# A change to a kernel

A Trainium2 kernel in Tile. Each change is traced through the code before it is run; then its result is given, and at the end why.

## The inputs

From the reference program:

~~~python
D_MODEL = 1024
BATCH = 1
SEQ = 256
DEPTH = 1
HEAD_DIM = 64
N_MOBA_HEADS = 8
N_FOX_HEADS = 8
MOBA_WIDTH = N_MOBA_HEADS * HEAD_DIM
FOX_WIDTH = N_FOX_HEADS * HEAD_DIM
MOBA_BLOCK = 256
MOBA_TOPK = 3
Q_CHUNK = 128
ROPE_THETA = 500000.0
ROPE_DIM = HEAD_DIM // 4
D_FF = 11 * D_MODEL // 4
CONV_WIDTH = 3
NORM_EPS = 1e-6
N_BRANCH = 2
NEG_INF = -1e30
IN_SPLITS = (MOBA_WIDTH, MOBA_WIDTH, MOBA_WIDTH, FOX_WIDTH, FOX_WIDTH, FOX_WIDTH, N_FOX_HEADS, N_BRANCH * D_MODEL)
IN_COLS = sum(IN_SPLITS)
kernel_name = "hybrid_moba_fox_gated_convffn"
_drawn_inputs = setup_inputs
def setup_inputs(seed: int = 0) -> dict:
    key = jax.random.key(seed)
    ks = jax.random.split(key, 18)
    f32 = jnp.float32
    def nrm(k, shape, scale):
        return jax.random.normal(k, shape, f32) * scale
    def gain(k, shape):
        return 1.0 + 0.02 * jax.random.normal(k, shape, f32)
    return {
        "x": nrm(ks[0], (BATCH, SEQ, D_MODEL), 1.0),
        "attn_norm_g": gain(ks[1], (DEPTH, D_MODEL)),
        "w_in": nrm(ks[2], (DEPTH, D_MODEL, IN_COLS), D_MODEL ** -0.5),
        "b_forget": nrm(ks[3], (DEPTH, N_FOX_HEADS), 0.1),
        "b_gate": nrm(ks[4], (DEPTH, N_BRANCH, D_MODEL), 0.1),
        "moba_q_norm_g": gain(ks[5], (DEPTH, HEAD_DIM)),
        "moba_k_norm_g": gain(ks[6], (DEPTH, HEAD_DIM)),
        "fox_q_norm_g": gain(ks[7], (DEPTH, HEAD_DIM)),
        "fox_k_norm_g": gain(ks[8], (DEPTH, HEAD_DIM)),
        "w_branch_moba": nrm(ks[9], (DEPTH, MOBA_WIDTH, D_MODEL), MOBA_WIDTH ** -0.5),
        "w_branch_fox": nrm(ks[10], (DEPTH, FOX_WIDTH, D_MODEL), FOX_WIDTH ** -0.5),
        "w_out": nrm(ks[11], (DEPTH, D_MODEL, D_MODEL), D_MODEL ** -0.5),
        "ffn_norm_g": gain(ks[12], (DEPTH, D_MODEL)),
        "w_ffn_up": nrm(ks[13], (DEPTH, D_MODEL, 2 * D_FF), D_MODEL ** -0.5),
        "ffn_conv_w": nrm(ks[14], (DEPTH, CONV_WIDTH, D_FF), CONV_WIDTH ** -0.5),
        "ffn_conv_b": nrm(ks[15], (DEPTH, D_FF), 0.02),
        "w_ffn_down": nrm(ks[16], (DEPTH, D_FF, D_MODEL), D_FF ** -0.5),
    }
def setup_inputs(seed=0):
    import zlib
    import numpy as np
    out = dict(_drawn_inputs(seed))
    spreads = {}
    factors = {'attn_norm_g': 4.832,
     'b_forget': 3.153,
     'b_gate': 3.687,
     'moba_q_norm_g': 8.0,
     'moba_k_norm_g': 8.0,
     'fox_q_norm_g': 8.0,
     'fox_k_norm_g': 8.0,
     'ffn_norm_g': 4.056,
     'ffn_conv_b': 5.646}
    for name, (base, spread) in spreads.items():
        noise = np.random.default_rng([zlib.crc32(name.encode()), seed]).standard_normal(out[name].shape)
        drawn = base * np.exp(spread * noise) if base else spread * noise
        out[name] = __import__('jax').numpy.asarray(drawn.astype(out[name].dtype))
    for name, factor in factors.items():
        out[name] = (out[name] * factor).astype(out[name].dtype)
    return out
~~~

## The kernel

This version passes the check below.

~~~python
from contextlib import ExitStack
import numpy as np
import concourse.bass as bass
import concourse.tile as tile
from concourse import mybir
from concourse._compat import with_exitstack
F32 = mybir.dt.float32
F32R = mybir.dt.float32r
BF16 = mybir.dt.bfloat16
AF = mybir.ActivationFunctionType
ALU = mybir.AluOpType
AX = mybir.AxisListType
PSUM = bass.MemoryType.PSUM
DRAM = bass.MemoryType.DRAM
P = 128
S = 256
NT = 2
D = 1024
KT = D // P
HD = 64
NH = 8
W4 = 512
DFF = 2816
NF = DFF // P
EPS = 1e-6
BIG = 1e30
HALF = 8
RB, HB, AHEAD = 3, 6, 5
NWARM = 9
SOON = 45
GAPS = (160, 96)
HX = S + 8
HEADW = HX + 2 * W4
C_G2, C_BG, C_CW, C_CB, C_QG, C_BF, C_GR = 0, 8, 24, 90, 112, 116, 124
C_END = 156
@with_exitstack
def decoder_block(ctx, tc, a, out):
    nc = tc.nc
    sb = ctx.enter_context(tc.tile_pool(name="sb", bufs=1))
    ps = ctx.enter_context(tc.tile_pool(name="ps", bufs=1, space=PSUM))
    dr = ctx.enter_context(tc.tile_pool(name="dr", bufs=1, space=DRAM))
    ctx.enter_context(tc.manual_schedule(engines={mybir.EngineType.PE}))
    def T(shape, tag, bufs=1, dt=F32):
        return sb.tile(shape, dt, tag=tag, bufs=bufs, name=tag)
    def bank():
        return ps.tile([P, 512], F32, tag="bank", bufs=8, name="bank")
    def gap(tag, n):
        nc.gpsimd.memset(T([P, n // 4], tag), 0.0)
    def T16(n, tag, dt=F32R):
        t = T([P, n * S + 64], tag, 1, dt)
        return t[:, 4:4 + n * S].rearrange("p (k t) -> p k t", k=n)
    gap("gap0", GAPS[0])
    for tag in ("whi", "wlo"):
        T([P, 1088], tag, HB, F32R)
    gap("gap1", GAPS[1])
    for tag in ("xh", "xl", "oh", "ol"):
        T16(KT, tag)
    for tag in ("qT", "kT", "aT"):
        T16(4, tag)
    nc.scalar.preload_act_table_set("natural_log_exp_and_others")
    chunks = [("qkv", m, h) for m in range(4) for h in range(2)]
    chunks += [("wg", c) for c in range(KT)]
    chunks += [("wb", c) for c in range(4)]
    chunks += [("wo", c) for c in range(4)]
    for j in range(NF // 2):
        chunks += [("wu", 2 * j), ("wu", 2 * j + 1)]
        if j > 0:
            chunks.append(("wd", j - 1))
    chunks.append(("wd", NF // 2 - 1))
    units = [(("head", k), 0) for k in range(KT)] + [(c, h) for c in chunks for h in range(2)]
    pos = {u: i for i, u in enumerate(units)}
    split = {}
    loads = {}
    rs_done = []
    state = {"next": 0, "raw": None}
    def after(i, j):
        tc.add_manual_dep(i.ins, j.ins.name, mybir.DependencyInfo(mybir.DependencyClass.NoSync, mybir.DependencyReason.DATA), reason="order")
    def load(upto):
        while state["next"] <= min(upto, len(units) - 1):
            c, h = units[state["next"]]
            if c[0] == "head":
                k = c[1]
                if k < 2:
                    raw = gates[:, 4 * k:4 * k + 4].rearrange("p a b t -> p (a b t)")
                    for s0, s1 in ((0, HX + W4), (HX + W4, HEADW)):
                        loads[c] = nc.sync.dma_start(raw[:, s0:s1], a["head"][k][:, s0:s1])
                    x, g, raw = raw[:, 0:S], raw[:, S:S + 1], raw[:, HX:HEADW]
                    nc.gpsimd.tensor_copy(xT[:, k], x)
                else:
                    if k % 2 == 0:
                        state["raw"] = T([P, 2048], "raw", RB)
                    raw = state["raw"][:, k % 2 * 1024:(k % 2 + 1) * 1024]
                    x, g = xT[:, k], g1[:, k:k + 1]
                    nc.sync.dma_start(x, a["head"][k][:, 0:S])
                    loads[c] = nc.sync.dma_start(raw, a["head"][k][:, HX:HEADW])
                xlo = split_x(k, x, g)
                at, n = 44, 2 if k < 2 else 1
            else:
                at, n = 44 if c[0] == "qkv" else 0, 1
                if h == 0:
                    src = a[c[0]]
                    for j in c[1:]:
                        src = src[j]
                    state["raw"] = T([P, 2048], "raw", RB)
                    loads[c] = nc.sync.dma_start(state["raw"], src)
                raw = state["raw"][:, h * 1024:(h + 1) * 1024]
            hi = T([P, 1088], "whi", HB, F32R)[:, at:at + 1024]
            lo = T([P, 1088], "wlo", HB, F32R)[:, at:at + 1024]
            w = 1024 // n
            for j in range(n):
                s = slice(j * w, (j + 1) * w)
                i = nc.scalar.activation(hi[:, s], raw[:, s], AF.Copy)
                d = nc.vector.tensor_tensor(lo[:, s], raw[:, s], hi[:, s].bitcast(F32), op=ALU.subtract)
                if (c, h) == (("qkv", 0, 1), 0):
                    after(i, rs_done[0])
                    after(d, rs_done[1])
                if c[0] == "head" and j == 0:
                    after(d, xlo)
            if c[0] == "head":
                square_x(k, x, i)
            split[c, h] = (hi, lo)
            state["next"] += 1
    def use(c, h):
        load(min(pos[c, h] + AHEAD, KT + 1) if c[0] == "head" else pos[c, h] + AHEAD)
        return split.pop((c, h))
    gates = T([P, KT, 2, S], "gates")
    sm = T([P, C_END], "sm")
    g1 = T([P, KT], "g1")
    nc.scalar.dma_start(g1, a["g1"])
    def col(c, n=1):
        return sm[:, c:c + n]
    xT = T([P, KT, S], "xT")
    xh = T16(KT, "xh")
    xl = T16(KT, "xl")
    xss = T([P, 2, S], "xss")
    xsq = []
    def split_x(k, x, g):
        if k < 2:
            nc.vector.tensor_scalar_mul(xh[:, k], x, g)
        else:
            nc.scalar.activation(xh[:, k], x, AF.Copy, scale=g)
        return nc.vector.scalar_tensor_tensor(xl[:, k], x, g, xh[:, k].bitcast(F32), op0=ALU.mult, op1=ALU.subtract)
    def square_x(k, x, i):
        sq = T([P, 512], "sq", 2)[:, 0:S]
        after(nc.scalar.activation(sq, x, AF.Square), i)
        if k == 1:
            nc.gpsimd.tensor_tensor(xss[:, 1], xsq[0], sq, op=ALU.add)
        elif k > 1:
            nc.gpsimd.tensor_tensor(xss[:, k % 2], xss[:, (k + 1) % 2], sq, op=ALU.add)
        xsq.append(sq)
    warm = nc.const_aps.tensor(1.0, (P, 512), BF16)
    wp = bank()
    for j in range(NWARM):
        nc.tensor.matmul(wp, warm[:, 0:P], warm, start=True, stop=True)
    load(5)
    ones1 = T([P, 1], "ones1")
    nc.vector.memset(ones1, 1.0)
    cst = T([P, 840], "cst")
    ident = cst[:, 0:128]
    tri = cst[:, 128:256]
    ones = cst[:, 256:384]
    mask3 = cst[:, 384:768]
    cos2 = cst[:, 768:832].rearrange("p (t c) -> p t c", t=NT)
    sel = cst[:, 832:840]
    wfr = T([P, KT, NH], "wfr")
    wfg = T([P, KT, 32], "wfg")
    nc.gpsimd.memset(wfg, 0.0)
    gq = T([P, 2], "gq")
    def tables():
        for t, n in ((sm, "smalls"), (cst, "consts"), (wfr, "wf")):
            after(nc.sync.dma_start(t, a[n]), loads["head", KT - 1])
        nc.vector.tensor_scalar_mul(gq, sm[:, C_QG:C_QG + 4:2], -HD ** -0.5)
        nc.vector.tensor_tensor(wfg[:, :, 0:NH], wfr, g1[:, :, None].to_broadcast([P, KT, NH]), op=ALU.mult)
    def rsqrt_mean(dst, ss, n, shape, tag, bufs=2):
        w = T([P, 3] + shape, tag, bufs)
        v, y, t = w[:, 0], w[:, 1], w[:, 2]
        nc.vector.tensor_scalar(v, ss, 1.0 / n, EPS, op0=ALU.mult, op1=ALU.add)
        i = nc.scalar.activation(t, v, AF.Ln), nc.scalar.activation(y, t, AF.Exp, scale=-0.5)
        nc.vector.scalar_tensor_tensor(t, v, -0.5, y, op0=ALU.mult, op1=ALU.mult)
        nc.vector.tensor_tensor(t, t, y, op=ALU.mult)
        d = nc.vector.scalar_tensor_tensor(dst, t, 1.5, y, op0=ALU.add, op1=ALU.mult)
        return i + (d,)
    rs = T([P, NT], "rs")
    rope = []
    def norm1():
        ssp = bank()
        for t in range(NT):
            nc.tensor.matmul(ssp[:, t:t + 1], xss[:, 1, t * P:(t + 1) * P], ones1, start=True, stop=True)
        rs_done.extend(rsqrt_mean(rs, ssp[:, 0:NT], D, [NT], "rsv")[1:])
        for i in range(2):
            gr = sm[:, C_GR + 16 * i:C_GR + 16 * (i + 1)][:, None, :].to_broadcast([P, NT, 16])
            rc = T([P, NT, 16], f"rc{i}")
            rsn = T([P, NT, 16], f"rsn{i}")
            nc.vector.tensor_tensor(rc, cos2[:, :, 0:16], gr, op=ALU.mult)
            nc.vector.tensor_tensor(rsn, cos2[:, :, 16:32], gr, op=ALU.mult)
            rope.append((rc, rsn))
    V = T([P, NT, 2 * W4], "V")
    def project_qk(k, pts):
        wh, wl = use(("head", k), 0)
        for m, pt in enumerate(pts):
            rh, rl = wh[:, m * W4:(m + 1) * W4], wl[:, m * W4:(m + 1) * W4]
            for i, (lhs, rhs) in enumerate(((xh, rh), (xl, rh), (xh, rl))):
                for t in range(NT):
                    nc.tensor.matmul(pt[t], lhs[:, k, t * P:(t + 1) * P], rhs, start=(k == 0 and i == 0), stop=(k == KT - 1 and i == 2))
    def project(m, pt, h):
        for hh in range(2):
            wh, wl = use(("qkv", m - 2, h), hh)
            for k2 in range(2):
                k = 4 * h + 2 * hh + k2
                rh, rl = wh[:, k2 * 512:(k2 + 1) * 512], wl[:, k2 * 512:(k2 + 1) * 512]
                for i, (lhs, rhs) in enumerate(((xh, rh), (xl, rh), (xh, rl))):
                    for t in range(NT):
                        nc.tensor.matmul(pt[t], lhs[:, k, t * P:(t + 1) * P], rhs, start=(k == 0 and i == 0), stop=(k == KT - 1 and i == 2))
    def finish_v(pt, m):
        for t in range(NT):
            nc.scalar.activation(V[:, t, m * W4:(m + 1) * W4], pt[t], AF.Copy, scale=rs[:, t:t + 1])
    def finish_qk(br, pts):
        n = len(pts)
        ss = T([P, 2, NT, NH], "ss", 2)[:, 0:n]
        for m, (isk, pt) in enumerate(pts):
            for t in range(NT):
                sq = T([P, W4], "sq", 2)
                nc.scalar.activation(sq, pt[t], AF.Square, scale=rs[:, t:t + 1])
                nc.vector.tensor_reduce(ss[:, m, t], sq.rearrange("p (h d) -> p h d", h=NH), axis=AX.X, op=ALU.add)
        f = T([P, 2, NT, NH], "qf", 2)[:, 0:n]
        rsqrt_mean(f.rearrange("p m t h -> p (m t h)"), ss.rearrange("p m t h -> p (m t h)"), HD, [n * NT * NH], "qfv")
        nc.vector.tensor_tensor(f, f, rs[:, None, :, None].to_broadcast([P, n, NT, NH]), op=ALU.mult)
        qns = []
        for m, (isk, pt) in enumerate(pts):
            qn = T([P, NT, NH, HD], "qn", 2)
            qns.append(qn)
            for t in range(NT):
                nc.vector.tensor_tensor(qn[:, t], pt[t].rearrange("p (h d) -> p h d", h=NH),
                                        f[:, m, t, :, None].to_broadcast([P, NH, HD]), op=ALU.mult)
            if br == 0:
                rc, rsn = rope[isk]
                p1 = T([P, NT, NH, 16], "p1", 1)
                p2 = T([P, NT, NH, 16], "p2", 1)
                x16 = qn[:, :, :, 0:16]
                nc.vector.tensor_tensor(p1, x16, rc[:, :, None, :].to_broadcast([P, NT, NH, 16]), op=ALU.mult)
                nc.vector.tensor_tensor(p2, x16, rsn[:, :, None, :].to_broadcast([P, NT, NH, 16]), op=ALU.mult)
                nc.vector.tensor_tensor(qn[:, :, :, 0:8], p1[:, :, :, 0:8], p2[:, :, :, 8:16], op=ALU.add)
                nc.vector.tensor_tensor(qn[:, :, :, 8:16], p1[:, :, :, 8:16], p2[:, :, :, 0:8], op=ALU.add)
        return qns
    qT = T16(4, "qT", F32)
    kT = T16(4, "kT", F32)
    halves = (slice(0, HD), slice(HD, P))
    def turn_qk(qn, br, isk):
        g = col(C_QG + 2 * br + 1) if isk else gq[:, br:br + 1]
        tp = banks()
        for t in range(NT):
            for b in range(4):
                for h, r in enumerate(halves):
                    src = qn[r, t, 2 * b:2 * b + 2].rearrange("p h d -> p (h d)")
                    nc.tensor.transpose(tp[h][:, (4 * t + b) * HD:(4 * t + b + 1) * HD], src, ident[r, r])
        dst = (kT if isk else qT).rearrange("p b (t h c) -> p h t b c", t=NT, h=2)
        for h in range(2):
            src = tp[h].rearrange("p (t b c) -> p t b c", t=NT, b=4)
            nc.scalar.activation(dst[:, h], src, AF.Copy, scale=g)
    rsB = T([P, S], "rsB")
    bias = T([P, NH, 384], "bias")
    cc = T([P, NT, NH], "cc")
    fg = {}
    def forget_a():
        fp = bank()
        for k in range(KT):
            r = slice(32 * (k % 4), 32 * (k % 4 + 1))
            nc.tensor.matmul(fp[r, :S], wfg[:, k], xT[:, k], start=(k < 4), stop=(k >= 4))
        rp = fp[:, S:]
        for t in range(NT):
            nc.tensor.matmul(rp[:, t * P:(t + 1) * P], rs[:, t:t + 1].to_broadcast([P, P]), ident, start=True, stop=True)
        fs = gates[:, 0, 0]
        nc.vector.tensor_copy(fs, fp[:, :S])
        nc.vector.tensor_copy(rsB, rp)
        fg["fs"] = fs
    def row(i):
        return gates[:NH, i // 2, i % 2]
    def forget_b():
        ft = bank()[:NH, 0:S]
        nc.tensor.matmul(ft, sel, fg["fs"], start=True, stop=True)
        nc.vector.tensor_tensor(row(1), ft, rsB[:NH], op=ALU.mult)
    def forget_chain():
        bf = col(C_BF)[:NH]
        z, az, e, u, l, d, r = (row(i) for i in range(1, 8))
        nc.scalar.activation(az, z, AF.Abs, bias=bf)
        nc.scalar.activation(e, az, AF.Exp, scale=-1.0)
        nc.vector.tensor_scalar_add(u, e, 1.0)
        nc.scalar.activation(l, u, AF.Ln)
        nc.scalar.activation(r, l, AF.Exp, scale=-1.0)
        nc.vector.scalar_tensor_tensor(d, u, -1.0, e, op0=ALU.add, op1=ALU.subtract)
        nc.gpsimd.tensor_tensor(d, d, r, op=ALU.mult)
        nc.gpsimd.tensor_tensor(l, l, d, op=ALU.subtract)
        nc.vector.tensor_scalar(z, z, bf, 0.0, op0=ALU.add, op1=ALU.min)
        nc.gpsimd.tensor_tensor(z, z, l, op=ALU.subtract)
        cT = T([NH, S], "cT")
        nc.vector.tensor_tensor_scan(cT, nc.const_aps.tensor(1.0, (NH, S), F32), z, 0.0, ALU.mult, ALU.add)
        cd = dr.tile([NH, S], F32, name="cd")
        nc.gpsimd.dma_start(cd, cT)
        cB = gates[:, 4:].rearrange("p a b t -> p (a b) t")
        nc.gpsimd.dma_start(cB, bass.AP(tensor=cd.tensor, offset=cd.offset, ap=[[0, P], [S, NH], [1, S]]))
        fg.update(cT=cT, cB=cB)
    def forget_c():
        cp = bank()[:, 0:16]
        for t in range(NT):
            nc.tensor.transpose(cp[:, t * NH:(t + 1) * NH], fg["cT"][:, t * P:(t + 1) * P], ident[:NH, :NH])
        nc.vector.tensor_copy(cc, cp.rearrange("p (t h) -> p t h", t=NT))
    def forget_bias():
        for j, (kb, t) in enumerate([(0, 0), (0, 1), (1, 1)]):
            dst = bias[:, :, j * P:(j + 1) * P]
            nc.vector.tensor_tensor(dst, fg["cB"][:, :, kb * P:(kb + 1) * P], cc[:, t, :, None].to_broadcast([P, NH, P]), op=ALU.subtract)
            if j != 1:
                nc.vector.tensor_tensor(dst, dst, mask3[:, None, 0:128].to_broadcast([P, NH, P]), op=ALU.add)
    oh = T16(KT, "oh")
    ol = T16(KT, "ol")
    probs = {}
    last_exp = []
    def scores(br, pairs):
        if len(pairs) == 2:
            sps = [banks() for _ in pairs]
            at = [((0, 0), (0, P)), ((1, 0), (1, P))]
        else:
            sps = [banks() for _ in range(3)]
            at = [((0, 0), (0, P)), ((0, 3 * P), (1, 0)), ((2, 0), (1, S)), ((2, P), (2, S))]
        def piece(n, t, j):
            b, o = at[n][t]
            return sps[b][j][:, o:o + (t + 1) * P]
        for t in range(NT):
            ts, us = slice(t * P, (t + 1) * P), slice(0, (t + 1) * P)
            for n, pair in enumerate(pairs):
                for j, r in enumerate(halves):
                    nc.tensor.matmul(piece(n, t, j), qT[r, pair, ts], kT[r, pair, us], start=True, stop=True)
        for n, pair in enumerate(pairs):
            softmax(br, pair, [[piece(n, t, j) for t in range(NT)] for j in range(2)])
    def softmax(br, pair, sps):
        s = T([P, 2, 384], "s", 4)
        nm = T([P, 2, 2], "nm", 4)
        l = T([P, 2, 2], "l", 4)
        for j in range(2):
            h = 2 * pair + j
            sp = sps[j]
            for i, c in enumerate((slice(0, 128), slice(128, 384))):
                nc.vector.tensor_tensor_reduce(s[:, j, c], sp[i], mask3[:, c] if br == 0 else bias[:, h, c],
                                               scale=1.0, scalar=3e38, op0=ALU.add, op1=ALU.min, accum_out=nm[:, j, i:i + 1])
            for i, c in enumerate((slice(0, 128), slice(128, 384))):
                last_exp[:] = [nc.scalar.activation(s[:, j, c], s[:, j, c], AF.Exp, scale=-1.0, bias=nm[:, j, i:i + 1], accum_out=l[:, j, i:i + 1])]
        r = T([P, 2, 2], "r", 4)
        nc.vector.reciprocal(r, l)
        for j in range(2):
            for i, c in enumerate((slice(0, 128), slice(128, 384))):
                nc.vector.tensor_scalar_mul(s[:, j, c], s[:, j, c], r[:, j, i:i + 1])
        probs[br, pair] = s
    def turn(br):
        pT = T([P, 4, 2, 384], "pT")
        tps = [banks() for _ in range(3)]
        for g in range(24):
            pair, j, b = g // 6, g // 3 % 2, g % 3
            s = probs[br, pair]
            for h, r in enumerate(halves):
                nc.tensor.transpose(tps[g // 8][h][:, g % 8 * HD:(g % 8 + 1) * HD], s[r, j, b * P:(b + 1) * P], ident[r, r])
        dst = pT.rearrange("p q j (b h c) -> p h (q j b) c", b=3, h=2)
        for i in range(3):
            for h in range(2):
                nc.scalar.activation(dst[:, h, 8 * i:8 * i + 8], tps[i][h].rearrange("p (g c) -> p g c", g=8), AF.Copy)
        for pair in range(4):
            probs[br, pair] = pT[:, pair]
    def values(br):
        for pp in range(2):
            op = bank()
            for i, c in enumerate((slice(0, 256), slice(256, 384))):
                for q in range(2):
                    pair = 2 * pp + q
                    for j, r in enumerate(halves):
                        vc = br * W4 + (2 * pair + j) * HD
                        nc.tensor.matmul(op[r, q * S + i * P:(q + 1) * S], V[:, i, vc:vc + HD], probs[br, pair][:, j, c],
                                         start=(i == 0 and q == 0), stop=(i == 1 and q == 1))
            b = slice(4 * br + 2 * pp, 4 * br + 2 * pp + 2)
            o2 = op.rearrange("p (b t) -> p b t", b=2)
            nc.scalar.activation(oh[:, b], o2, AF.Copy)
            nc.vector.tensor_tensor(ol[:, b], o2, oh[:, b].bitcast(F32), op=ALU.subtract)
    def twin(kind, c, dst, mh, ml, late=False, between=None):
        for h in range(2):
            wh, wl = use((kind, c), h)
            turns = [(i, k4) for k4 in range(4) for i in range(2)] if late and h else [(i, k4) for i in range(2) for k4 in range(4)]
            for i, k4 in turns:
                o = dst[:, i * S:(i + 1) * S]
                k = 4 * h + k4
                w = slice(k4 * 256 + i * P, k4 * 256 + (i + 1) * P)
                nc.tensor.matmul(o, wh[:, w], mh[:, k], start=(k == 0 and i == 0), stop=False)
                nc.tensor.matmul(o, wh[:, w], ml[:, k], start=False, stop=False)
                nc.tensor.matmul(o, wl[:, w], mh[:, k], start=False, stop=(k == KT - 1 and i == 1))
            if h == 0 and between:
                between()
    def gate(c):
        gp = bank()
        twin("wg", c, gp, xh, xl)
        nc.vector.tensor_tensor(gates[:, c], gp.rearrange("p (b t) -> p b t", b=2), rsB[:, None, :].to_broadcast([P, 2, S]), op=ALU.mult)
    def gate_sigmoid(c):
        for br in range(2):
            i = nc.scalar.activation(gates[:, c, br], gates[:, c, br], AF.Sigmoid, bias=col(C_BG + br * KT + c))
            after(i, last_exp[0])
        return i
    def soon():
        return tc.high_priority(offset=SOON)
    def banks():
        return [bank() for _ in range(NT)]
    pq, pk, pv = banks(), banks(), banks()
    for k in range(KT):
        project_qk(k, (pq, pk))
        if k == 2:
            tables()
    with soon():
        norm1()
        qn, kn = finish_qk(0, ((0, pq), (1, pk)))
    project(2, pv, 0)
    project(2, pv, 1)
    finish_v(pv, 0)
    pq, pk, pv = banks(), banks(), banks()
    project(3, pq, 0)
    project(3, pq, 1)
    turn_qk(qn, 0, 0)
    with soon():
        forget_a()
    turn_qk(kn, 0, 1)
    with soon():
        qn, = finish_qk(1, ((0, pq),))
    project(4, pk, 0)
    with soon():
        forget_b()
        scores(0, (0, 1))
    forget_chain()
    project(4, pk, 1)
    with soon():
        kn, = finish_qk(1, ((1, pk),))
        scores(0, (2, 3))
    project(5, pv, 0)
    project(5, pv, 1)
    finish_v(pv, 1)
    gate(0)
    with soon():
        forget_c()
        forget_bias()
    turn(0)
    gate(1)
    values(0)
    turn_qk(qn, 1, 0)
    turn_qk(kn, 1, 1)
    gate(2)
    with soon():
        scores(1, (0, 1, 2, 3))
    gate(3)
    gate(4)
    gate(5)
    gate(6)
    turn(1)
    gate(7)
    values(1)
    sig = [gate_sigmoid(c) for c in range(KT)]
    tables = [nc.scalar.preload_act_table_set("natural_log_exp_and_others")]
    for i in sig:
        after(tables[0], i)
    mh = T16(KT, "xh")
    ml = T16(KT, "xl")
    for c in range(4):
        bp = banks()
        for br in range(2):
            wh, wl = use(("wb", c), br)
            for j in range(2):
                o = bp[j][:, br * S:(br + 1) * S]
                for k in range(4):
                    w = slice(k * 256 + j * P, k * 256 + (j + 1) * P)
                    nc.tensor.matmul(o, wh[:, w], oh[:, 4 * br + k], start=(k == 0), stop=False)
                    nc.tensor.matmul(o, wh[:, w], ol[:, 4 * br + k], start=False, stop=False)
                    nc.tensor.matmul(o, wl[:, w], oh[:, 4 * br + k], start=False, stop=(k == 3))
        for j in range(2):
            b = 2 * c + j
            m2 = T([P, 2, S], "sq", 2)
            nc.vector.tensor_tensor(m2, bp[j].rearrange("p (b t) -> p b t", b=2), gates[:, b], op=ALU.mult)
            nc.vector.tensor_tensor(m2[:, 0], m2[:, 0], m2[:, 1], op=ALU.add)
            nc.scalar.activation(mh[:, b], m2[:, 0], AF.Copy)
            nc.vector.tensor_tensor(ml[:, b], m2[:, 0], mh[:, b].bitcast(F32), op=ALU.subtract)
    hh = T16(KT, "oh")
    hl = T16(KT, "ol")
    acc = [bank() for _ in range(4)]
    x1 = xT
    sqs = T([P, S], "sqs")
    for c in range(4):
        for h in range(2):
            wh, wl = use(("wo", c), h)
            j = 2 * (c % 2) + h
            for i in range(2):
                o = acc[j][:, i * S:(i + 1) * S]
                for k4 in range(4):
                    k = 4 * (c // 2) + k4
                    w = slice(k4 * 256 + i * P, k4 * 256 + (i + 1) * P)
                    nc.tensor.matmul(o, wh[:, w], mh[:, k], start=(k == 0 and i == 0), stop=False)
                    nc.tensor.matmul(o, wh[:, w], ml[:, k], start=False, stop=False)
                    nc.tensor.matmul(o, wl[:, w], mh[:, k], start=False, stop=(k == KT - 1 and i == 1))
            if c >= 2:
                xx = x1[:, 2 * j:2 * j + 2]
                nc.vector.tensor_tensor(xx, acc[j].rearrange("p (b t) -> p b t", b=2), xx, op=ALU.add)
                for b in (2 * j, 2 * j + 1):
                    g = col(C_G2 + b)
                    nc.scalar.activation(hh[:, b], x1[:, b], AF.Copy, scale=g)
                    nc.vector.scalar_tensor_tensor(hl[:, b], x1[:, b], g, hh[:, b].bitcast(F32), op0=ALU.mult, op1=ALU.subtract)
                sq = T([P, 2, S], "sq", 2)
                nc.scalar.activation(sq, xx, AF.Square)
                if j == 0:
                    nc.gpsimd.tensor_tensor(sqs, sq[:, 0], sq[:, 1], op=ALU.add)
                else:
                    nc.gpsimd.tensor_tensor(sqs, sqs, sq[:, 0], op=ALU.add)
                    nc.gpsimd.tensor_tensor(sqs, sqs, sq[:, 1], op=ALU.add)
    sp = bank()
    rs2 = T([P, S], "rs2")
    acts = {}
    def up(f):
        up_ = bank()
        twin("wu", f, up_, hh, hl, f == 0, norm2 if f == 1 else None)
        return up_
    def norm2():
        nc.tensor.matmul(sp[:, 0:S], ones, sqs, start=True, stop=True)
        i = rsqrt_mean(rs2, sp[:, 0:S], D, [S], "s", 4)
        after(i[0], tables[0])
        tables.append(nc.scalar.preload_act_table_set("silu_and_others"))
        after(tables[1], i[1])
    def finish_up(f, up_):
        ev = T([P, 2, S], "sq", 2)
        nc.vector.tensor_tensor(ev, up_.rearrange("p (b t) -> p b t", b=2), rs2[:, None, :].to_broadcast([P, 2, S]), op=ALU.mult)
        u, g = ev[:, 0], ev[:, 1]
        w = T([P, 3, S], "s", 4)
        cv, sl, av = w[:, 0], w[:, 1], w[:, 2]
        nc.scalar.activation(cv, g, AF.Identity, scale=col(C_CW + 2 * NF + f), bias=col(C_CB + f))
        nc.vector.scalar_tensor_tensor(cv[:, 1:], g[:, 0:S - 1], col(C_CW + NF + f), cv[:, 1:], op0=ALU.mult, op1=ALU.add)
        nc.vector.scalar_tensor_tensor(cv[:, 2:], g[:, 0:S - 2], col(C_CW + f), cv[:, 2:], op0=ALU.mult, op1=ALU.add)
        i = nc.scalar.activation(sl, cv, AF.Silu)
        if f < 2:
            after(i, tables[1])
        nc.vector.tensor_tensor(av, u, sl, op=ALU.mult)
        if f % 2 == 0:
            acts[f // 2] = T16(4, ("qT", "kT", "aT")[f // 2 % 3])
        ah, al = acts[f // 2][:, f % 2], acts[f // 2][:, 2 + f % 2]
        nc.scalar.activation(ah, av, AF.Copy)
        nc.vector.tensor_tensor(al, av, ah.bitcast(F32), op=ALU.subtract)
    acc = [bank() for _ in range(5)]
    yy = T([P, KT, S], "gates")
    def down(p):
        ac = acts.pop(p)
        last = p == NF // 2 - 1
        w2 = [use(("wd", p), h) for h in range(2)]
        order = [(h, d) for d in ((0, 1), (2, 3), (4, 5), (6,), (7,)) for h in range(2)] if last else [(h, (d,)) for h in range(2) for d in range(KT)]
        for h, ds in order:
            wh, wl = w2[h]
            ah, al = ac[:, h], ac[:, 2 + h]
            for d in ds:
                b = 4 if d == 7 else d // 2
                c = d % 2 if d < 6 else 0
                o = acc[b][:, c * S:(c + 1) * S]
                w = slice(d * P, (d + 1) * P)
                nc.tensor.matmul(o, wh[:, w], ah, start=(p == 0 and h == 0 and c == 0), stop=False)
                nc.tensor.matmul(o, wh[:, w], al, start=False, stop=False)
                nc.tensor.matmul(o, wl[:, w], ah, start=False, stop=(last and h == 1 and d == ds[-1]))
            if last and h == 1:
                n = len(ds)
                y = yy[:, ds[0]:ds[0] + n]
                nc.vector.tensor_tensor(y, acc[b][:, 0:n * S].rearrange("p (b t) -> p b t", b=n), x1[:, ds[0]:ds[0] + n], op=ALU.add)
                nc.sync.dma_start(out[:, ds[0]:ds[0] + n], y)
    for j in range(NF // 2):
        u = up(2 * j)
        if j > 0:
            finish_up(2 * j, u)
        v = up(2 * j + 1)
        if j == 0:
            finish_up(0, u)
        finish_up(2 * j + 1, v)
        if j > 0:
            down(j - 1)
    down(NF // 2 - 1)
def _layout(i):
    f = np.float32
    x = i["x"][0]
    w = i["w_in"][0]
    k128 = lambda m: m.reshape(-1, P, m.shape[1]).transpose(1, 0, 2)
    c = np.ascontiguousarray
    a = {}
    qkv = w[:, :6 * W4].reshape(2, 4, P, 6, W4)
    a["qkv"] = c(qkv[:, :, :, 2:].transpose(3, 0, 2, 1, 4).reshape(4, 2, P, 2048))
    a["head"] = c(np.concatenate([x.T.reshape(KT, P, S), np.tile(i["attn_norm_g"][0].reshape(KT, P, 1), (1, 1, 8)), qkv[:, :, :, 0:2].reshape(KT, P, 2 * W4)], 2))
    a["wf"] = c(k128(w[:, 6 * W4:6 * W4 + NH]))
    wg = w[:, 6 * W4 + NH:].reshape(KT, P, 2, KT, P)
    a["wg"] = c(wg.transpose(3, 1, 0, 2, 4).reshape(KT, P, 2048))
    wb = np.concatenate([i["w_branch_moba"][0], i["w_branch_fox"][0]]).reshape(KT, P, 4, 256)
    a["wb"] = c(wb.transpose(2, 1, 0, 3).reshape(4, P, 2048))
    wo = i["w_out"][0].reshape(2, 4, P, 2, 2, 256)
    a["wo"] = c(wo.transpose(0, 3, 2, 4, 1, 5).reshape(4, P, 2048))
    wu = i["w_ffn_up"][0].reshape(KT, P, 2, NF, P)
    a["wu"] = c(wu.transpose(3, 1, 0, 2, 4).reshape(NF, P, 2048))
    a["wd"] = c(i["w_ffn_down"][0].reshape(NF // 2, 2, P, D).transpose(0, 2, 1, 3).reshape(NF // 2, P, 2048))
    sm = np.empty((P, C_END), f)
    a["g1"] = c(i["attn_norm_g"][0].reshape(KT, P).T)
    sm[:, C_G2:C_G2 + 8] = i["ffn_norm_g"][0].reshape(KT, P).T
    sm[:, C_BG:C_BG + 16] = i["b_gate"][0].reshape(2 * KT, P).T
    sm[:, C_CW:C_CW + 66] = i["ffn_conv_w"][0].reshape(3 * NF, P).T
    sm[:, C_CB:C_CB + 22] = i["ffn_conv_b"][0].reshape(NF, P).T
    gm = ["moba_q_norm_g", "moba_k_norm_g", "fox_q_norm_g", "fox_k_norm_g"]
    for j, n in enumerate(gm):
        sm[0:64, C_QG + j] = sm[64:128, C_QG + j] = i[n][0]
        if j < 2:
            sm[0:16, C_QG + j] = sm[64:80, C_QG + j] = 1.0
            sm[:, C_GR + 16 * j:C_GR + 16 * (j + 1)] = i[n][0][None, 0:16]
    sm[:, C_BF:C_BF + 8] = 0.0
    sm[0:8, C_BF] = i["b_forget"][0]
    a["smalls"] = sm
    cs = np.zeros((P, 840), f)
    cs[:, 0:128] = np.eye(P)
    tri = np.tril(np.ones((P, P), f))
    cs[:, 128:256] = tri.T
    cs[:, 256:384] = 1.0
    mask = np.where(tri > 0, f(0), f(BIG))
    cs[:, 384:512] = mask
    cs[:, 640:768] = mask
    inv = np.power(f(500000.0), -np.arange(HALF, dtype=f) * f(2.0) / f(16)).astype(f)
    ang = np.arange(S, dtype=f)[:, None] * inv[None]
    co, si = np.cos(ang), np.sin(ang)
    tab = np.concatenate([co, co, si, -si], 1).reshape(NT, P, 32).transpose(1, 0, 2)
    cs[:, 768:832] = tab.reshape(P, 64)
    cs[np.arange(P) % 32 < NH, 832 + np.arange(P)[np.arange(P) % 32 < NH] % 32] = 1.0
    a["consts"] = cs
    return a
def kernel(**inputs):
    import concourse.bacc as bacc
    from concourse.bass_utils import run_bass_kernel_spmd
    inputs = {k: np.asarray(v) for k, v in inputs.items()}
    arrays = _layout(inputs)
    nc = bacc.Bacc("TRN2", target_bir_lowering=False, num_devices=1, dynamic_dma_scratch_size=4096)
    args = {n: nc.dram_tensor("in_" + n, v.shape, mybir.dt.from_np(v.dtype), kind="ExternalInput").ap() for n, v in arrays.items()}
    out = nc.dram_tensor("out_0", (P, KT, S), F32, kind="ExternalOutput").ap()
    with tile.TileContext(nc) as tc:
        decoder_block(tc, args, out)
    r = run_bass_kernel_spmd(nc, [{"in_" + n: v for n, v in arrays.items()}], core_ids=[0])
    return np.ascontiguousarray(r.results[0]["out_0"].transpose(2, 1, 0)).reshape(1, S, D)
~~~

## The check

Each version is built for the chip and then run in the instruction-level simulator with its race detector on. The run must end, and the outputs must be finite and agree with the reference within bounds. A version can fail by a data race, a semaphore race, a deadlock, NaN or inf, wrong values, a read of memory that it has not written, or a refusal by the build. The simulator fills memory that was never written with NaN and refuses most reads of bytes that still belong to an earlier tile. Tile gives a tile its slot at its first write; tiles of one tag take their slots in the order in which the code first writes them, while other ready work may be reordered; a deadlock over slots is found when the kernel is built.

## Change 1, to the kernel above

~~~diff
--- before.py
+++ after.py
@@ -29,6 +29,7 @@
 NWARM = 9
 SOON = 45
 GAPS = (160, 96)
+QUARTERS = ((0, 1), (3, 2))
 HX = S + 8
 HEADW = HX + 2 * W4
 C_G2, C_BG, C_CW, C_CB, C_QG, C_BF, C_GR = 0, 8, 24, 90, 112, 116, 124
@@ -294,22 +295,25 @@
         nc.gpsimd.tensor_tensor(z, z, l, op=ALU.subtract)
         cT = T([NH, S], "cT")
         nc.vector.tensor_tensor_scan(cT, nc.const_aps.tensor(1.0, (NH, S), F32), z, 0.0, ALU.mult, ALU.add)
+        swapped = T([NH, P], "cS")
+        for c in range(2):
+            nc.gpsimd.tensor_copy(swapped[:, c * HD:(c + 1) * HD], cT[:, S - (c + 1) * HD:S - c * HD])
         cd = dr.tile([NH, S], F32, name="cd")
         nc.gpsimd.dma_start(cd, cT)
         cB = gates[:, 4:].rearrange("p a b t -> p (a b) t")
         nc.gpsimd.dma_start(cB, bass.AP(tensor=cd.tensor, offset=cd.offset, ap=[[0, P], [S, NH], [1, S]]))
-        fg.update(cT=cT, cB=cB)
+        fg.update(cS=(cT[:, 0:P], swapped), cB=cB)
     def forget_c():
         cp = bank()[:, 0:16]
         for t in range(NT):
-            nc.tensor.transpose(cp[:, t * NH:(t + 1) * NH], fg["cT"][:, t * P:(t + 1) * P], ident[:NH, :NH])
+            nc.tensor.transpose(cp[:, t * NH:(t + 1) * NH], fg["cS"][t], ident[:NH, :NH])
         nc.vector.tensor_copy(cc, cp.rearrange("p (t h) -> p t h", t=NT))
     def forget_bias():
         for j, (kb, t) in enumerate([(0, 0), (0, 1), (1, 1)]):
             dst = bias[:, :, j * P:(j + 1) * P]
             nc.vector.tensor_tensor(dst, fg["cB"][:, :, kb * P:(kb + 1) * P], cc[:, t, :, None].to_broadcast([P, NH, P]), op=ALU.subtract)
             if j != 1:
-                nc.vector.tensor_tensor(dst, dst, mask3[:, None, 0:128].to_broadcast([P, NH, P]), op=ALU.add)
+                nc.vector.tensor_tensor(dst, dst, mask3[:, None, j * P:(j + 1) * P].to_broadcast([P, NH, P]), op=ALU.add)
     oh = T16(KT, "oh")
     ol = T16(KT, "ol")
     probs = {}
@@ -325,10 +329,13 @@
             b, o = at[n][t]
             return sps[b][j][:, o:o + (t + 1) * P]
         for t in range(NT):
-            ts, us = slice(t * P, (t + 1) * P), slice(0, (t + 1) * P)
             for n, pair in enumerate(pairs):
-                for j, r in enumerate(halves):
-                    nc.tensor.matmul(piece(n, t, j), qT[r, pair, ts], kT[r, pair, us], start=True, stop=True)
+                for c, q in enumerate(QUARTERS[t]):
+                    for j, r in enumerate(halves):
+                        nc.tensor.matmul(piece(n, t, j)[halves[c], 0:(q + 1) * HD], qT[r, pair, q * HD:(q + 1) * HD], kT[r, pair, 0:(q + 1) * HD], start=True, stop=True)
+                    if q % 2 == 0:
+                        for j, r in enumerate(halves):
+                            nc.tensor.matmul(piece(n, t, j)[halves[c], (q + 1) * HD:(q + 2) * HD], warm[r, 0:HD], warm[r, 0:HD], start=True, stop=True)
         for n, pair in enumerate(pairs):
             softmax(br, pair, [[piece(n, t, j) for t in range(NT)] for j in range(2)])
     def softmax(br, pair, sps):
@@ -366,13 +373,16 @@
     def values(br):
         for pp in range(2):
             op = bank()
-            for i, c in enumerate((slice(0, 256), slice(256, 384))):
+            for b, (i, t) in enumerate(((0, 0), (0, 1), (1, 1))):
                 for q in range(2):
                     pair = 2 * pp + q
                     for j, r in enumerate(halves):
                         vc = br * W4 + (2 * pair + j) * HD
-                        nc.tensor.matmul(op[r, q * S + i * P:(q + 1) * S], V[:, i, vc:vc + HD], probs[br, pair][:, j, c],
-                                         start=(i == 0 and q == 0), stop=(i == 1 and q == 1))
+                        p = probs[br, pair][:, j, b * P:(b + 1) * P]
+                        if t:
+                            p = p.rearrange("p (h c) -> p h c", h=2)[:, ::-1]
+                        nc.tensor.matmul(op[r, q * S + t * P:q * S + (t + 1) * P], V[:, i, vc:vc + HD], p,
+                                         start=(b == 0 and q == 0), stop=(b == 2 and q == 1))
             b = slice(4 * br + 2 * pp, 4 * br + 2 * pp + 2)
             o2 = op.rearrange("p (b t) -> p b t", b=2)
             nc.scalar.activation(oh[:, b], o2, AF.Copy)
@@ -616,7 +626,7 @@
     cs[:, 256:384] = 1.0
     mask = np.where(tri > 0, f(0), f(BIG))
     cs[:, 384:512] = mask
-    cs[:, 640:768] = mask
+    cs[:, 640:768] = np.concatenate([mask[64:], mask[:64]])
     inv = np.power(f(500000.0), -np.arange(HALF, dtype=f) * f(2.0) / f(16)).astype(f)
     ang = np.arange(S, dtype=f)[:, None] * inv[None]
     co, si = np.cos(ang), np.sin(ang)
~~~

### Trace

1. The hunks in order.
- `QUARTERS = ((0, 1), (3, 2))`: a new constant; query tile 1 holds quarter 3 on partitions 0-63 and quarter 2 on 64-127.
- `forget_chain`: new SBUF tile `swapped`, tag "cS", [8, 128] fp32, two GpSimd copies from `cT`; `fg["cS"]` replaces `fg["cT"]`.
- `forget_c`: the transposes read `cT[:, 0:P]` and `swapped`.
- `forget_bias`: the mask slice becomes `mask3[:, j*P:(j+1)*P]`.
- `scores`: each piece is written by 64-row matmuls, plus bf16 fill matmuls from `warm`; same "bank" tag, same `at` tables.
- `values`: three 128-column blocks in place of two; the moving operand is reversed in halves for `t = 1`; new start/stop.
- `_layout`: `cs[:, 640:768]` becomes the mask with its row halves swapped.

2. `swapped`. With S = 256, HD = 64: c = 0 writes columns 0:64 from `cT[:, 192:256]`; c = 1 writes 64:128 from `cT[:, 128:192]`. All 128 columns are written before the transpose, in the order quarter 3, quarter 2, as `QUARTERS[1]`. Both operands are SBUF, legal for GpSimd; VectorE writes `cT`, and Tile tracks that read and the PE read of `swapped`. The two copies stay on partitions 0-7 and do not read each other. Growth is 512 bytes per partition. So `cc[p, 1]` belongs to query 192+p for p < 64 and 128+(p-64) above.

3. Masks. `mask3 = cst[:, 384:768]`: columns 0:128 the mask, 128:256 zero, 256:384 the swapped mask. Row p < 64 of the swapped mask is `mask[64+p]`, local query 64+p, global 192+p: it matches quarter 3. Row p ≥ 64 is `mask[p-64]`, global 128+(p-64): quarter 2. In `forget_bias`, j = 0 takes 0:128, j = 2 takes 256:384, j = 1 takes none. Keys (`cB`, columns) keep natural order. Bias and mask agree with the row order.

4. Coverage of the score pieces. t = 0, piece width 128: c = 0, q = 0 writes partitions 0-63, columns 0:64, fill 64:128; c = 1, q = 1 writes partitions 64-127, columns 0:128. t = 1, width 256: c = 0, q = 3 writes partitions 0-63, columns 0:256; c = 1, q = 2 writes partitions 64-127, columns 0:192, fill 192:256. Every byte read by `softmax` is written. Widest write with four pairs: offset 2·128 = 256 plus 256 gives 512, inside the bank; (0, 384) plus 128 gives 512.

5. Do the fills disturb the values? Each fill element is the sum of 64 products 1·1 = 64. Fill one: queries 0-63, keys 64-127, where the mask is `BIG`. Fill two: queries 128-191, keys 192-255, mask rows `mask[0:64]`, columns 64:128, `BIG`. 64 + 1e30 never wins the `ALU.min`, since each row has its diagonal unmasked, and `Exp` with `scale=-1.0` gives 0. Finite and without effect.

6. PSUM bits in `scores`. Every matmul has `start=True, stop=True`. The Trainium skill, page "PSUM — Partial Sum Buffer", states that such a matmul clears bits, not data, and overwrites its own output; earlier pieces in the bank keep their data. Nothing accumulates here.

7. Bank conflict between row tiles? `piece(n, t, j)` returns `sps[b][j]`, so row half j = 0 (`r` = 0:64) writes only bank index 0 of each pair and j = 1 only index 1. The fills use `warm[r, 0:HD]` with the same j, so they follow that split. The same page warns that two row tiles must not write one bank at once; here each bank sees one row tile, and the two values of c are column tiles on partitions 0-63 and 64-127, which that page allows within one bank. Output starts 0 and 64 and operand starts 0 and 64 are valid tile positions; lhs and rhs share `r`. Both fill operands are bf16 with an fp32 PSUM output, the dtypes of the warm-up matmul. How `const_aps.tensor` lowers a slice starting at partition 64 is not in the printed lines.

8. `turn`, unchanged, with the new rows. Transpose h takes `s[r, j, block b]` and lands at columns `(b h c)` of `pT`. For b = 1 and 2, h = 0 is quarter 3 and h = 1 is quarter 2. `p.rearrange("p (h c) -> p h c", h=2)[:, ::-1]` starts at element 64, steps -64, then 64 contiguous elements: quarter 2, then quarter 3, natural token order for `op[r, q*S + 128 : q*S + 256]`. Both runs stay inside the 128-column block and the same partition; 128 moving elements meet 128 output columns. b = 0 has t = 0, quarters (0, 1), no reversal. The Trainium skill does not say that TensorE refuses a negative outer step on the moving operand; the index arithmetic itself is in bounds.

9. Accumulation in `values`, one bank, per j on quadrants 0-1 or 2-3. b = 0, q = 0: start, j = 0 and j = 1 each clear their own quadrants and write columns 0:128. b = 0, q = 1: columns 256:384, bits clear, overwrite. b = 1 (i = 0, t = 1): columns 128:256 and 384:512, bits clear, overwrite with `V[:, 0]` times keys 0-127. b = 2 (i = 1): the same columns, bits set, add `V[:, 1]` times keys 128-255. All 512 columns are written, only one start per quadrant pair, and stop falls on the last pass. All these matmuls contract over 128 partitions, one row tile.

10. Slots and order. No `bank()` call is added or moved, so slot demand on the eight banks is as before; "cS" has one tile in one slot. PE order under `manual_schedule`: `forget_c` comes after `gate(0)`, and `swapped` depends only on the scan, which needs no later PE work. No cycle arises. `fg["cT"]` has no remaining reader.

11. Weighing. Rows, masks, forget bias and the reversal form one consistent permutation, and no unwritten read appears. The riskiest new access is the pair of column-tile writes into shared score banks, closed by `return sps[b][j][...]`, which keeps one row tile per bank. The residual risk is a build refusal of the reversed moving operand or of the sliced `warm`, which no printed line decides. The forecast is a pass.

Verdict before the run: it passes the check (chance of passing: 77 in 100).

### Result

The version passed the check. It also gave the right result on a Trainium2 chip.

## Why change 1 passed

A near version read memory that it had not written, or went out of bounds:

~~~text
RuntimeError: Attempt to read data for psum tensor bank_660 (id: 28) accessed memory that's potentially conflicting with
  - bank_571 (line 47, id: 24)
~~~

From that version to this one:

~~~diff
--- before.py
+++ after.py
@@ -151,7 +151,7 @@
         xsq.append(sq)
     warm = nc.const_aps.tensor(1.0, (P, 512), BF16)
-    wp = [bank() for _ in range(8)]
+    wp = bank()
     for j in range(NWARM):
-        nc.tensor.matmul(wp[j % 8], warm[:, 0:P], warm, start=True, stop=True)
+        nc.tensor.matmul(wp, warm[:, 0:P], warm, start=True, stop=True)
     load(5)
     ones1 = T([P, 1], "ones1")
@@ -334,4 +334,7 @@
                     for j, r in enumerate(halves):
                         nc.tensor.matmul(piece(n, t, j)[halves[c], 0:(q + 1) * HD], qT[r, pair, q * HD:(q + 1) * HD], kT[r, pair, 0:(q + 1) * HD], start=True, stop=True)
+                    if q % 2 == 0:
+                        for j, r in enumerate(halves):
+                            nc.tensor.matmul(piece(n, t, j)[halves[c], (q + 1) * HD:(q + 2) * HD], warm[r, 0:HD], warm[r, 0:HD], start=True, stop=True)
         for n, pair in enumerate(pairs):
             softmax(br, pair, [[piece(n, t, j) for t in range(NT)] for j in range(2)])
~~~

The change splits each score piece into 64-row quarters and computes keys only up to `(q + 1) * HD`, while `softmax` is unchanged: `tensor_tensor_reduce(s[:, j, c], sp[i], ...)` reads the whole piece, 128 partitions by `(t + 1) * P` columns. For even q the score matmul stops 64 columns short: q = 0 leaves partitions 0-63, columns 64:128; q = 2 leaves partitions 64-127, columns 192:256.

The lines under `if q % 2 == 0:` write exactly `(q + 1) * HD:(q + 2) * HD` from `warm`. Each element is 64, and the mask adds `BIG` there, so `Exp` with `scale=-1.0` gives 0. They use `piece(n, t, j)` with the same `r`, so each bank keeps one row tile.

The near version lacks these fills. Its only other difference spreads the warm-up matmuls over eight `bank()` tiles that nothing reads, so they give a later score tile no written byte of its own. Its message reports a read of `bank_660` touching bytes of `bank_571`, likely the slot's earlier tile; it names no instruction, likely that reduce. The deciding rule is the check's: most reads of bytes still belonging to an earlier tile are refused, masked or not. Before the change, one matmul wrote the whole piece. Finite stale values would likely vanish under `BIG` on a chip; not run.

The trace in hindsight. Step 4 decided it: it listed the two gaps, columns 64:128 and 192:256, and the fills that cover them; step 5 showed the value 64 is masked. Step 11 ranked the column-tile writes as the riskiest access, whereas the near version's run points to the coverage closed in step 4. Two doubts rested on unprinted lowering: the slice of `warm` from partition 64 (step 7) and the reversed moving operand `[:, ::-1]` (step 8). The build accepted both. The right result on the chip shows that the reversal worked in this kernel; for the slice it shows only that the masked fills did no harm.

To carry over. When a change narrows matmul outputs to skip masked regions of a PSUM tile, list by partition and column what the unchanged reader still covers, and check that the current tile writes every such byte first, since a later mask does not make the read acceptable to the simulator.
